# A change to a kernel

A Trainium2 kernel in Tile. Each change is traced through the code before it is run; then its result is given, and at the end why.

## The reference

~~~python
import jax, jax.numpy as jnp
from jax import lax
import numpy as np
D_MODEL = 2048
BATCH = 1
SEQ = 1024
DEPTH = 1
DEC_BATCH = 8
DEC_SEQ = 16
PAST_LEN = 1024
CHUNK = 64
Q_BLOCK = 128
HEAD_DIM = 128
SB_HEADS = 8
RET_HEADS = 8
SB_WIDTH = SB_HEADS * HEAD_DIM
RET_WIDTH = RET_HEADS * HEAD_DIM
MIX_WIDTH = SB_WIDTH + RET_WIDTH
IN_WIDTH = 4 * SB_WIDTH + 4 * RET_WIDTH
ROPE_BASE = 10000.0
EPS = 1e-6
kernel_name = "sandwich_hymba_stickbreak_retention_step"
def rms_norm(x, g):
    xf = x.astype(jnp.float32)
    y = xf * lax.rsqrt(jnp.mean(xf * xf, axis=-1, keepdims=True) + EPS)
    return (y * g.astype(jnp.float32)).astype(x.dtype)
def head_rms_norm(o, g, dtype):
    b, t, h, d = o.shape
    of = o.astype(jnp.float32)
    y = of * lax.rsqrt(jnp.mean(of * of, axis=-1, keepdims=True) + EPS)
    y = y.reshape(b, t, h * d) * g.astype(jnp.float32)
    return y.astype(dtype)
def rope(x, pos):
    half = HEAD_DIM // 2
    inv = ROPE_BASE ** (-jnp.arange(half, dtype=jnp.float32) / half)
    ang = pos.astype(jnp.float32)[:, None] * inv[None, :]
    cos = jnp.cos(ang)[None, :, None, :]
    sin = jnp.sin(ang)[None, :, None, :]
    xf = x.astype(jnp.float32)
    x1, x2 = xf[..., :half], xf[..., half:]
    out = jnp.concatenate([x1 * cos - x2 * sin, x1 * sin + x2 * cos], axis=-1)
    return out.astype(x.dtype)
def project(h, w_in, pos):
    b, t, _ = h.shape
    p = jnp.einsum('btd,de->bte', h, w_in)
    widths = [SB_WIDTH] * 4 + [RET_WIDTH] * 4
    splits = list(np.cumsum(widths)[:-1])
    q_sb, k_sb, v_sb, gate_sb, q_r, k_r, v_r, gate_r = jnp.split(p, splits, axis=-1)
    heads = lambda a, nh: a.reshape(b, t, nh, HEAD_DIM)
    q_sb, k_sb, v_sb = heads(q_sb, SB_HEADS), heads(k_sb, SB_HEADS), heads(v_sb, SB_HEADS)
    q_r = rope(heads(q_r, RET_HEADS), pos)
    k_r = rope(heads(k_r, RET_HEADS), pos) * (HEAD_DIM ** -0.5)
    v_r = heads(v_r, RET_HEADS)
    return q_sb, k_sb, v_sb, gate_sb, q_r, k_r, v_r, gate_r
def stick_breaking_block(q, k, v, q_start):
    tq, tk = q.shape[1], k.shape[1]
    z = jnp.einsum('bqhd,bkhd->bhqk', q.astype(jnp.float32), k.astype(jnp.float32)) * (HEAD_DIM ** -0.5)
    q_pos = q_start + jnp.arange(tq)
    k_pos = jnp.arange(tk)
    strict = (k_pos[None, :] < q_pos[:, None])[None, None]
    log_beta = jax.nn.log_sigmoid(z)
    log_keep = jnp.where(strict, jax.nn.log_sigmoid(-z), 0.0)
    later = lax.cumsum(log_keep, axis=3, reverse=True) - log_keep
    a = jnp.where(strict, jnp.exp(log_beta + later), 0.0)
    return jnp.einsum('bhqk,bkhd->bqhd', a.astype(v.dtype), v)
def retention_chunk(q, k, v, s, log_gamma):
    n = q.shape[1]
    idx = jnp.arange(n, dtype=jnp.float32)
    lg = log_gamma[:, None]
    decay_read = jnp.exp(lg * (idx + 1.0))
    decay_write = jnp.exp(lg * (jnp.float32(n) - 1.0 - idx))
    intra = jnp.exp(lg[:, :, None] * jnp.abs(idx[:, None] - idx[None, :]))
    qf, kf, vf = q.astype(jnp.float32), k.astype(jnp.float32), v.astype(jnp.float32)
    sf = s.astype(jnp.float32)
    scores = jnp.einsum('bihd,bjhd->bhij', qf, kf) * intra[None]
    o = jnp.einsum('bhij,bjhe->bihe', scores, vf)
    o = o + jnp.einsum('bihd,bhde->bihe', qf, sf) * decay_read.T[None, :, :, None]
    s_new = sf * jnp.exp(lg * jnp.float32(n))[None, :, :, None] + jnp.einsum('bjhd,hj,bjhe->bhde', kf, decay_write, vf)
    return o.astype(v.dtype), s_new.astype(s.dtype)
def retention_prompt(q, k, v, s0, log_gamma):
    b, t, h, d = q.shape
    nc = t // CHUNK
    to_chunks = lambda a: a.reshape(b, nc, CHUNK, h, d).transpose(1, 0, 2, 3, 4)
    def step(s, qkv):
        qc, kc, vc = qkv
        o, s = retention_chunk(qc, kc, vc, s, log_gamma)
        return s, o
    s_fin, o = lax.scan(step, s0, (to_chunks(q), to_chunks(k), to_chunks(v)))
    return o.transpose(1, 0, 2, 3, 4).reshape(b, t, h, d), s_fin
def merge(o_sb, o_r, gate_sb, gate_r, g_sb, g_r, w_out):
    y_sb = head_rms_norm(o_sb, g_sb, gate_sb.dtype) * jax.nn.silu(gate_sb)
    y_r = head_rms_norm(o_r, g_r, gate_r.dtype) * jax.nn.silu(gate_r)
    y = jnp.concatenate([y_sb, y_r], axis=-1)
    return jnp.einsum('bte,ed->btd', y, w_out)
def setup_inputs(seed: int = 0) -> dict:
    key = jax.random.key(seed)
    ks = jax.random.split(key, 11)
    f32 = jnp.float32
    nrm = jax.random.normal
    return {
        "x_prompt": nrm(ks[0], (BATCH, SEQ, D_MODEL), f32),
        "x_sample": nrm(ks[1], (DEC_BATCH, DEC_SEQ, D_MODEL), f32),
        "cache_sb_k": nrm(ks[2], (DEPTH, DEC_BATCH, PAST_LEN, SB_HEADS, HEAD_DIM), f32),
        "cache_sb_v": nrm(ks[3], (DEPTH, DEC_BATCH, PAST_LEN, SB_HEADS, HEAD_DIM), f32),
        "state_ret": nrm(ks[4], (DEPTH, DEC_BATCH, RET_HEADS, HEAD_DIM, HEAD_DIM), f32),
        "norm_pre": 1.0 + 0.05 * nrm(ks[5], (DEPTH, D_MODEL), f32),
        "w_in": nrm(ks[6], (DEPTH, D_MODEL, IN_WIDTH), f32) * (D_MODEL ** -0.5),
        "sb_head_norm": 1.0 + 0.05 * nrm(ks[7], (DEPTH, SB_WIDTH), f32),
        "ret_head_norm": 1.0 + 0.05 * nrm(ks[8], (DEPTH, RET_WIDTH), f32),
        "w_out": nrm(ks[9], (DEPTH, MIX_WIDTH, D_MODEL), f32) * (MIX_WIDTH ** -0.5),
        "norm_post": 1.0 + 0.05 * nrm(ks[10], (DEPTH, D_MODEL), f32),
    }
def reference(x_prompt, x_sample, cache_sb_k, cache_sb_v, state_ret,
              norm_pre, w_in, sb_head_norm, ret_head_norm, w_out, norm_post):
    log_gamma = jnp.log(1.0 - 2.0 ** (-5.0 - jnp.arange(RET_HEADS, dtype=jnp.float32)))
    t_p = x_prompt.shape[1]
    t_s = x_sample.shape[1]
    past = cache_sb_k.shape[2]
    pos_p = jnp.arange(t_p, dtype=jnp.int32)
    pos_s = past + jnp.arange(t_s, dtype=jnp.int32)
    xp, xs = x_prompt, x_sample
    kp_l, vp_l, sp_l, ks_l, vs_l, ss_l = [], [], [], [], [], []
    for l in range(DEPTH):
        h = rms_norm(xp, norm_pre[l])
        q_sb, k_sb, v_sb, gate_sb, q_r, k_r, v_r, gate_r = project(h, w_in[l], pos_p)
        blocks = []
        for i0 in range(0, t_p, Q_BLOCK):
            i1 = min(i0 + Q_BLOCK, t_p)
            blocks.append(stick_breaking_block(q_sb[:, i0:i1], k_sb[:, :i1], v_sb[:, :i1], i0))
        o_sb = jnp.concatenate(blocks, axis=1)
        s0 = jnp.zeros((xp.shape[0], RET_HEADS, HEAD_DIM, HEAD_DIM), state_ret.dtype)
        o_r, s_p = retention_prompt(q_r, k_r, v_r, s0, log_gamma)
        out = merge(o_sb, o_r, gate_sb, gate_r, sb_head_norm[l], ret_head_norm[l], w_out[l])
        xp = xp + rms_norm(out, norm_post[l])
        kp_l.append(k_sb)
        vp_l.append(v_sb)
        sp_l.append(s_p)
        h = rms_norm(xs, norm_pre[l])
        q_sb, k_sb, v_sb, gate_sb, q_r, k_r, v_r, gate_r = project(h, w_in[l], pos_s)
        k_all = jnp.concatenate([cache_sb_k[l].astype(k_sb.dtype), k_sb], axis=1)
        v_all = jnp.concatenate([cache_sb_v[l].astype(v_sb.dtype), v_sb], axis=1)
        o_sb = stick_breaking_block(q_sb, k_all, v_all, past)
        o_r, s_s = retention_chunk(q_r, k_r, v_r, state_ret[l], log_gamma)
        out = merge(o_sb, o_r, gate_sb, gate_r, sb_head_norm[l], ret_head_norm[l], w_out[l])
        xs = xs + rms_norm(out, norm_post[l])
        ks_l.append(k_sb)
        vs_l.append(v_sb)
        ss_l.append(s_s)
    return (xp, xs, jnp.stack(kp_l), jnp.stack(vp_l), jnp.stack(sp_l),
            jnp.stack(ks_l), jnp.stack(vs_l), jnp.stack(ss_l))
_drawn_inputs = setup_inputs
def setup_inputs(seed=0):
    import zlib
    import numpy as np
    out = dict(_drawn_inputs(seed))
    spreads = {}
    factors = {}
    for name, (base, spread) in spreads.items():
        noise = np.random.default_rng([zlib.crc32(name.encode()), seed]).standard_normal(out[name].shape)
        drawn = base * np.exp(spread * noise) if base else spread * noise
        out[name] = __import__('jax').numpy.asarray(drawn.astype(out[name].dtype))
    for name, factor in factors.items():
        out[name] = (out[name] * factor).astype(out[name].dtype)
    return out
~~~

## The kernel

This version passes the check below. Parts that the changes do not touch are left out, as marked.

~~~python
import math
from contextlib import ExitStack, nullcontext
import concourse.bass as bass
import concourse.tile as tile
from concourse import mybir
from concourse._compat import with_exitstack
from concourse.masks import make_identity
F32 = mybir.dt.float32
F32R = mybir.dt.float32r
AF = mybir.ActivationFunctionType
ALU = mybir.AluOpType
PSUM = bass.MemoryType.PSUM
DRAM = bass.MemoryType.DRAM
P = 128
D = 2048
KT = D // P
H = 8
# ... lines 18 to 20 left out
PT = 8
NT = PT + 1
SAMPLE = PT
WQ = 4
# ... lines 25 to 29 left out
D_REST = 8
# ... lines 31 to 34 left out
L_STEP = (46, 46)
# ... lines 36 to 42 left out
V_BUFS = 6
D_RET = (7, 6)
D_RO = (32, 30)
D_RI = (30, 30)
D_TO = (40, 40)
D_TI = (30, 34)
D_KL = 29
# ... lines 50 to 56 stand in the diff
@with_exitstack
def tile_hybrid_step(
    ctx: ExitStack,
    tc: tile.TileContext,
    x_prompt,
# ... lines 62 to 83 left out
):
    nc = tc.nc
    GROUPS = (
        dict(tiles=(0, 1, 2, 3, SAMPLE), pieces=((0, 256), (256, 384))),
        dict(tiles=(4, 5, 6, 7), pieces=((0, 512),)),
# ... lines 89 to 97 left out
    def x_rows(t):
        return x_prompt[0, t * P : (t + 1) * P, :] if t < PT else xs_flat
    def y_rows(t):
        return y_prompt[0, t * P : (t + 1) * P, :] if t < PT else ys_flat
    const = ctx.enter_context(tc.tile_pool(name="const", bufs=1))
    scr = ctx.enter_context(tc.tile_pool(name="scr", bufs=1, space=DRAM))
    mp = ctx.enter_context(tc.tile_pool(name="mp", bufs=1))
    wp = ctx.enter_context(tc.tile_pool(name="wp", bufs=4))
    accp = ctx.enter_context(tc.tile_pool(name="accp", bufs=2, space=PSUM))
# ... lines 107 to 110 left out
    dec = const.tile([P, H, 8], F32, name="dec")
    gains = const.tile([P, 2, H], F32, name="gains")
    NB_TOK = GROUPS[1]["n"]
    s_h = scr.tile([P, KT, NB_TOK], F32, name="s_h")
    s_k = [scr.tile([P, NB_TOK], F32, name=f"s_k{h}") for h in range(H)]
    s_v = [scr.tile([P, 4, P], F32, name=f"s_v{h}") for h in range(H)]
    s_S = [scr.tile([P, P], F32, name=f"s_S{h}") for h in range(H)]
    s_ys = scr.tile([P, H, P], F32, name="s_ys")
    s_y = [scr.tile([P, 2 * H, g["n"]], F32, name=f"s_y{i}") for i, g in enumerate(GROUPS)]
    s_t = [scr.tile([P, H, 4, 512], F32, name=f"s_t{u}") for u in range(2)]
    s_sum = {n: scr.tile([P, H, 512], F32, name=f"s_{n}") for n in ("S1", "S2", "s3", "s4")}
    s_raw = scr.tile([P, 4, 512], F32, name="s_raw")
    ssq_s = const.tile([P, 4], F32, name="ssq_s")
    def split(hi, lo, src):
        nc.scalar.activation(hi, src, AF.Copy)
        nc.vector.tensor_tensor(lo, src, hi.bitcast(F32), ALU.subtract)
    def inv_rms(pool, ssq, n, name):
        shape = list(ssq.shape)
        v = pool.tile(shape, F32, name=f"{name}v")
        r = pool.tile(shape, F32, name=f"{name}r")
        u = pool.tile(shape, F32, name=f"{name}u")
        nc.vector.tensor_scalar(v, ssq, 1.0 / n, EPS, ALU.mult, ALU.add)
        nc.scalar.activation(r, v, AF.Sqrt)
        nc.vector.reciprocal(r, r)
        nc.vector.tensor_tensor(u, r, r, ALU.mult)
        nc.vector.tensor_tensor(u, u, v, ALU.mult)
# ... lines 137 to 142 left out
    product = [None]
    AFTER = mybir.DependencyInfo(mybir.DependencyClass.NoSync, mybir.DependencyReason.DATA)
    def place(inst):
        if product[0] is not None:
            tc.add_manual_dep(inst.ins, product[0].ins.name, AFTER, reason="placed behind a product")
    class Job:
        def __init__(self, steps, after=0):
            self.steps, self.at, self.done = steps, clock[0] + after, False
            jobs.append(self)
    def tick():
        clock[0] += 1
        for job in jobs:
            if job.at <= clock[0]:
                wait = next(job.steps, None)
                jobs.remove(job)
                if wait is None:
                    job.done = True
                else:
                    job.at = clock[0] + wait
                    jobs.append(job)
                return
    def drain(job):
        while job is not None and not job.done:
            tick()
    def moving_part(pool, n, q):
        return [pool.tile([P, WQ, n], F32R, name=f"m{s}{q}", tag=f"m{s}{q}") for s in "hl"]
    def moving(pool, n):
        return [list(x) for x in zip(*(moving_part(pool, n, q) for q in range(KT // WQ)))]
    def load_block(main, k, at, src):
        q, j = divmod(k, WQ)
        for o, m, ap in src(k):
            place(nc.sync.dma_start(main[1][q][:, j, at + o : at + o + m].bitcast(F32), ap))
    def cut_part(main, q, at, n):
        for j in range(0, WQ, 2):
            hi, lo = (x[q][:, j : j + 2, at : at + n] for x in main)
            place(nc.scalar.activation(hi, lo.bitcast(F32), AF.Copy))
            nc.vector.tensor_tensor(lo, lo.bitcast(F32), hi.bitcast(F32), ALU.subtract)
    FULL = "rq rk rv rg ret q k v sg", "rq rk rg ret q k sg"
    order = {
        0: [(step, h) for h in range(H) for step in FULL[h % 2].split()],
        1: [
            (s[:-1], int(s[-1]))
# ... lines 185 to 191 stand in the diff
    TOGETHER = {(0, "k", 7): ("sg",), (1, "rq", 0): ("rk", "rg", "k"), (1, "rg", 7): ("sg",)}
    REFILL = {
        0: {5: (("load", 0), ("load", 1)), 6: (("split", 0),), 7: (("split", 1),)},
        1: {2: (("load", 2),), 4: (("load", 3),), 6: (("split", 2),), 7: (("split", 3),)},
        2: {5: (("load", 0),), 6: (("load", 1),), 7: (("split", 0),)},
        3: {0: (("split", 1),), 1: (("load", 2),), 2: (("load", 3),)},
    }
    COLUMN = {"q": 0, "k": 1, "v": 2, "sg": 3, "rq": 4, "rk": 5, "rv": 6, "rg": 7}
    col = lambda i, h: i * H * P + h * P
    def column_load(name, k0, k, col, width):
        def load():
            wr = wp.tile([P, k, width], F32, name=name, tag="wr")
            rows = slice(k0 * P, (k0 + k) * P)
# ... lines 205 to 222 left out
    def projection_loads(step, h):
        if step == "x":
            return [both_load(k, col(COLUMN["v"], h)) for k in range(KT)]
        at = col(COLUMN[step], h)
        if step in ("v", "rv"):
# ... lines 228 to 231 left out
    for gi in range(2):
        skip = []
        for step, h in order[gi][1 - gi :]:
            if step == "ret" or (step, h) in skip:
                continue
            group = (step,) + TOGETHER.get((gi, step, h), ())
            skip += [(other, h) for other in group[1:]]
            loads = [projection_loads(other, h) for other in group]
            if len(group) == 1:
                to_load += loads[0]
# ... lines 242 to 248 stand in the diff
            return panel_load(rows, c * 512, 512)
        def load():
            wr = wp.tile([P, 512], F32, name="wrt", tag="wr")
            last_load[0] = nc.sync.dma_start(wr, s_t[u][:, k, "5674".index(name), :])
            return wr
        return load
    for half, u, names in UNITS:
        for name in names:
            to_load += [mixed_load(name, u, half * H // 2 + j) for j in range(H // 2)]
    def take_w():
        return to_load.pop(0)()
    def load_w(first=None, part=range(KT // WQ)):
        for w in part:
            wr = first[w]() if first else take_w()
            wh = wp.tile([P, WQ, P], F32R, name="wh", tag="wh")
            wl = wp.tile([P, WQ, P], F32R, name="wl", tag="wl")
            split(wh, wl, wr)
            yield w, wh, wl
    def products(mov, acc, pieces, w, wh, wl):
        hi, lo = mov
        for j in range(WQ):
            for n, (lhs, rhs) in enumerate(((wh, hi), (wh, lo), (wl, hi))):
                for a, (o, m) in zip(acc, pieces):
                    last = nc.tensor.matmul(
# ... lines 273 to 285 left out
        for w, wh, wl in load_w():
# ... lines 287 to 305 left out
        run.update(after=main, load=begin, split=lambda q: cut_part(main, q, 0, n))
    def project_rows(g, mov, dst, off):
        hi, lo = mov
        nt = len(g["tiles"])
        banks = [
            accp.tile([P, 2, 2 * P], F32, name=f"accn{b}", tag=f"acc{b % 2}") for b in range((nt + 1) // 2)
        ]
# ... lines 313 to 333 left out
        for b, bank in enumerate(banks):
# ... lines 335 to 339 left out
        hi, lo = mov
        banks = [accp.tile([P, 512], F32, name=f"accx{t}", tag=f"acc{1 - t // 2}") for t in range(4)]
# ... lines 342 to 355 left out
    with ExitStack() as s1:
        tp = s1.enter_context(tc.tile_pool(name="tp", bufs=1))
        ep = s1.enter_context(tc.tile_pool(name="ep", bufs=1))
        def evac_split(acc, hi, lo, off=0):
# ... lines 360 to 382 left out
        pair = {}
# ... lines 384 to 396 left out
        with tc.tile_pool(name="p0", bufs=2) as p0, tc.tile_pool(name="p0s", bufs=1) as p0s, tc.tile_pool(
            name="p0p", bufs=4, space=PSUM
        ) as p0p:
# ... lines 400 to 406 left out
                ssq = p0.tile([P, 1], F32, name="ssq", tag="ssq")
# ... lines 408 to 466 left out
                    hs = p0s.tile([P, KT, P], F32, name="hs", tag="hs")
# ... lines 468 to 480 left out
            drain(job)
# ... lines 482 to 485 left out
        ip = late.enter_context(tc.tile_pool(name="ip", bufs=1))
        psz = s1.enter_context(tc.tile_pool(name="psz", bufs=2, space=PSUM))
        psa = s1.enter_context(tc.tile_pool(name="psa", bufs=1, space=PSUM))
        psd = s1.enter_context(tc.tile_pool(name="psd", bufs=1, space=PSUM))
# ... lines 490 to 494 left out
        def turn_out(src, tag, q=nc.gpsimd):
# ... lines 496 to 505 left out
        def turn_in(s, raw, q=nc.sync):
# ... lines 507 to 540 left out
        begun = set()
        class Out:
            def __init__(self, nt, tag):
                self.nt = nt
                self.o = op.tile([P, nt, P], F32, name=tag, tag=tag, bufs=1)
                self.ssq = op.tile([P, nt], F32, name="ssq2", tag="ssq2", bufs=3)
            def done(self, i):
                sq = op.tile([P, P], F32, name="sq", tag="sq", bufs=1)
                nc.scalar.activation(sq, self.o[:, i, :], AF.Square, accum_out=self.ssq[:, i : i + 1])
            def finish(self, b, h, gates, gate, dst, sums=0):
                rs = inv_rms(op, self.ssq, P, "o")
                nc.vector.tensor_tensor(
                    self.o, self.o, rs.unsqueeze(2).to_broadcast([P, self.nt, P]), ALU.mult
                )
                flat = self.o.rearrange("p k d -> p (k d)")
                s = turn_out(flat, f"s_o{b}_{h}_{self.nt}")
                yield D_TO[phase[0]]
                turn_in(s, flat)
                yield D_TI[phase[0]]
                while gate not in gates:
                    yield 3
                gT = gates[gate]
                n = self.nt * P
                for k in range(self.nt):
                    c = slice(k * P, (k + 1) * P)
                    blk = op.tile([P, P], F32, name="oT", tag="oT", bufs=1)
                    untangle(blk, flat[:, c])
# ... lines 568 to 584 stand in the diff
            gi = phase[0]
            kinds = "psr" if tiles[0] else "pcd"
            rows = {}
            made = []
            def scores(i, s, w):
                n = (tiles[i] + 1) * P
                if s == 0:
                    rows[i] = row_tiles(n, kinds[i % 3])
                kp, be = rows[i]
# ... lines 594 to 613 left out
            banks = {}
            def values(i, j0, j1):
# ... lines 616 to 619 left out
                at = rows[i][0][:, : (t + 1) * P].rearrange("p (k q) -> p k q", q=P)
# ... lines 621 to 630 left out
            for i, t in enumerate(tiles):
                at = i * L_STEP[gi]
# ... lines 633 to 638 left out
                cut = 4 if t > 4 else t + 1
# ... lines 640 to 769 left out
                ps = psz.tile([P, 512], F32, name="rs", tag="z")
# ... lines 771 to 852 left out
        def ret_branch(gi, g, h, ret):
            rq, rk = ret["rq"], ret["rk"]
# ... lines 855 to 859 left out
            raw = out.o.rearrange("p k d -> p (k d)")
# ... lines 861 to 873 left out
        def sb_branch(gi, tiles, h, q2, keys, kT, rest, ks):
# ... lines 875 to 894 left out
            out = yield from stick_breaking(tiles, h, q2, keys, rest)
            vn = rest["vn"]
            nc.scalar.dma_start(
                v_prompt[0, 0, tiles[0] * P : (tiles[0] + 4) * P, h, :].rearrange("(t p) d -> p t d", p=P),
                vn[:, off : off + 4, :],
            )
# ... lines 901 to 907 stand in the diff
            def __init__(self, gi, h, last):
                self.gi, self.h, self.last = gi, h, last
                self.rest, self.ret = {}, {}
                self.sb_job = self.ret_job = self.sg_acc = self.q2 = self.k2 = None
                self.g = GROUPS[gi]
                self.tiles = self.g["tiles"][:4]
                self.sample = takes_sample(gi, h)
                self.pieces = WITH_SAMPLE if self.sample else PROMPT_ONLY
            def rows_of(self, acc):
                return [(a, o, min(m, NB_TOK - o)) for a, (o, m) in acc]
            def drain_last(self, kind):
                if self.last:
                    drain(getattr(self.last, kind + "_job"))
                    drain({"sb": self.last.rest, "ret": self.last.ret}[kind]["end"])
            def do_rq(self):
                if (self.gi, "rq", self.h) in TOGETHER:
                    banks = [accp.tile([P, 512], F32, name="acc", tag=f"acc{i}") for i in (0, 0, 1, 1)]
                    done = self.end_rq, self.end_rk, self.end_rg, self.end_k
# ... lines 926 to 928 left out
            def end_rq(self, acc):
                if self.last:
                    drain(self.last.ret_job)
# ... lines 932 to 937 left out
            def do_rv(self):
                pair["r"] = ep.tile([P, 5, 2, P], F32, name="rv", tag="rv")
                project_rows(self.g, mov, pair["r"], 0)
            def do_rg(self):
                if (self.gi, "rg", self.h) in TOGETHER:
# ... lines 943 to 946 left out
                    banks = [acc_banks(self.pieces) for _ in range(2)]
# ... lines 948 to 950 left out
            def end_rg(self, acc):
                self.drain_last("ret")
                self.ret["rg"] = gate(acc, "rg")
            def do_ret(self):
                if self.gi == 0 or self.h % 2 or self.h == 0:
                    self.ret["rv"] = pair["r"][:, :, self.h % 2, :]
                self.ret_job = Job(ret_branch(self.gi, self.g, self.h, self.ret), D_NAT[phase[0]])
            def do_q(self):
                nonlocal ip
                acc = project(self.pieces, mov)
                while self.last and "scored" not in self.last.rest:
                    tick()
                if (self.gi, self.h) == (1, 0):
                    drain(self.last.sb_job)
# ... lines 965 to 973 stand in the diff
                    drain(run["dec"])
                    qs = kq.tile([P, P], F32, name="qs", tag="qs")
                    nc.scalar.activation(qs, acc[1][0][:, 2 * P : 3 * P], AF.Copy)
                    run["dec"] = Job(decode(self.h, qs, self.rest), D_DEC)
                if self.k2:
                    self.start_sb()
            def do_k(self):
                if (self.gi, "k", self.h) in TOGETHER:
                    replace_operand(
                        NB_TOK,
# ... lines 984 to 987 left out
                    banks = [acc_banks(self.pieces) for _ in range(2)]
# ... lines 989 to 1005 left out
                self.k2 = [kq.tile([P, NB_TOK], F32R, name=f"k{c}", tag=f"k{c}") for c in "hl"]
# ... lines 1007 to 1009 left out
            def start_sb(self):
# ... lines 1011 to 1014 left out
                    old = [ip.tile([P, NB_TOK], F32R, name=f"kp{c}", tag=f"kold{c}") for c in "hl"]
                    split(*old, kp)
                    keys = [old, self.k2]
                last = self.last
# ... lines 1019 to 1024 left out
            def do_v(self):
                if self.last:
                    drain(self.last.sb_job)
                pair["s"] = ip.tile([P, 5 + 3 * self.gi, 2, P], F32, name="vn", tag="vn")
                project_rows(self.g, mov, pair["s"], 4 * self.gi)
                self.own_v()
            def do_x(self):
                banks = project_both(mov)
                drain(self.last.sb_job)
# ... lines 1034 to 1046 left out
            def do_sg(self):
# ... lines 1048 to 1051 left out
                sg = ep.tile([P, NB_TOK], F32, name="sg", tag="sg")
                for a, o, m in self.rows_of(acc):
                    gated(sg[:, o : o + m], a[:, :m])
                if self.sample:
                    drain(ends["d"])
# ... lines 1057 to 1060 left out
        run = {"dec": None}
        last = None
        mix = {}
        def sample_out(mov):
            for q in range(4):
                src = s_ys[:, WQ * q : WQ * q + WQ, :] if q < 2 else s_y[0][:, WQ * q : WQ * q + WQ, NB_TOK:]
# ... lines 1067 to 1071 left out
            hi, lo = mov
            for c in range(4):
                bank = psd.tile([P, 512], F32, name="sao", tag="pd")
                for k in range(KT):
                    wr = panel_load(k, c * 512, 512)()
                    wh = wp.tile([P, 512], F32R, name="who", tag="wh")
                    wl = wp.tile([P, 512], F32R, name="wlo", tag="wl")
# ... lines 1079 to 1085 left out
                raw = run["tq"].tile([P, 512], F32, name="raw", tag="raw")
                nc.scalar.activation(raw, bank, AF.Square, accum_out=ssq_s[:, c : c + 1])
                nc.vector.tensor_copy(raw, bank)
                nc.gpsimd.dma_start(s_raw[:, c, :], raw)
                yield D_SO
        def column_sums():
            for u in range(2):
                for k in range(H):
                    r = run["tq"].tile([P, 2, 2, 512], F32, name="tr", tag="tr")
                    t = run["tq"].tile([P, 4, 512], F32, name="ts", tag="ts")
                    for d in range(2):
                        rows = slice((d * H + k) * P, (d * H + k + 1) * P)
# ... lines 1098 to 1168 stand in the diff
                load_rope(gi)
            phase[0] = gi
            heads = []
            for h in range(H):
                heads.append(Head(gi, h, last))
                last = heads[-1]
            if gi == 0:
                heads[0].ret.update(zip(("rq", "rk", "rg"), first))
            for step, h in order[gi][4 - 4 * gi :]:
# ... lines 1178 to 1208 stand in the diff
            n = given[t, c] = given.get((t, c), 0) + 1
            end = n == (2 if t >= 4 and c % 2 == 0 else 4)
            if n == 1:
                nc.scalar.activation(o, bank, AF.Copy)
            elif end and t >= 4:
                nc.vector.scalar_tensor_tensor(o, bank, -1.0, o, ALU.mult, ALU.subtract)
            else:
                nc.vector.tensor_tensor(o, bank, o, ALU.add)
            if end:
                sq = rp.tile([P, 512], F32, name="sq3", tag="sq3")
                nc.scalar.activation(sq, o, AF.Square, accum_out=ssq[:, t, c : c + 1])
                nc.vector.tensor_tensor(o, o, gpost[:, c * 512 : (c + 1) * 512], ALU.mult)
        def scale(t, c, rs):
            o = outs[t][c]
            cs = slice(c * 512, (c + 1) * 512)
            if added(t, c):
                nc.scalar.activation(o, o, AF.Copy, scale=rs)
# ... lines 1226 to 1256 stand in the diff
            nc.vector.scalar_tensor_tensor(u, u, 3.0, r, ALU.add, ALU.mult)
            return u
        def finish_first():
            tot = rp.tile([P, 4], F32, name="tot")
            nc.vector.tensor_reduce(tot, ssq[:, 0:4], mybir.AxisListType.X, ALU.add)
            rs = inv_rms(rp, tot, D, "out")
            yield 2
            for t in range(4):
                for c in range(4):
                    scale(t, c, rs[:, t : t + 1])
                    yield 4
        def finish_sample():
            v = rp.tile([P, 1], F32, name="sv")
            nc.vector.tensor_reduce(v, ssq_s, mybir.AxisListType.X, ALU.add)
# ... lines 1271 to 1277 stand in the diff
                yield
# ... lines 1279 to 1297 stand in the diff
                else:
                    banks[name] = chain
                for combo in due.pop(step, ()):
                    cut(combo)
                x1, x2 = 2 * u, 2 * u + 1
                to = {"1": (0, x1), "2": (0, x1), "6": (0, x2), "3": (0, x2), "7": (4, x2), "5": (4, x2), "4": (4, x1)}
# ... lines 1304 to 1343 stand in the diff
_INS = [
    "x_prompt", "x_sample", "cache_sb_k", "cache_sb_v", "state_ret", "norm_pre", "w_in",
    "sb_head_norm", "ret_head_norm", "w_out", "norm_post",
]
_OUTS = [
    (1, PT * P, D), (NB, DS, D), (1, 1, PT * P, H, P), (1, 1, PT * P, H, P), (1, 1, H, P, P),
    (1, NB, DS, H, P), (1, NB, DS, H, P), (1, NB, H, P, P),
# ... lines 1351 to 1388 left out
def kernel(**inputs):
# ... lines 1390 to 1395 left out
    args = [
        nc.dram_tensor(n, a.shape, mybir.dt.from_np(a.dtype), kind="ExternalInput").ap()
        for n, a in data.items()
    ]
    for i, shape in enumerate(_OUTS):
        args.append(nc.dram_tensor(f"out_{i}", shape, F32, kind="ExternalOutput").ap())
# ... lines 1402 to 1405 left out
~~~

## The check

Each version is built for the chip and then run in the instruction-level simulator with its race detector on. The run must end, and the outputs must be finite and agree with the reference within bounds. A version can fail by a data race, a semaphore race, a deadlock, NaN or inf, wrong values, a read of memory that it has not written, or a refusal by the build. The simulator fills memory that was never written with NaN and refuses most reads of bytes that still belong to an earlier tile. Tile gives a tile its slot at its first write; tiles of one tag take their slots in the order in which the code first writes them, while other ready work may be reordered; a deadlock over slots is found when the kernel is built.

## Change 1, to the kernel above

~~~diff
--- before.py
+++ after.py
@@ -50,7 +50,7 @@
 D_LATE = 28
 D_FIN = 4
 D_SO = 25
-D_CS = 56
+D_CS = 14
 EPS = 1e-6
 SCALE = 1.0 / math.sqrt(P)
 LOG_GAMMA = [math.log(1.0 - 2.0 ** (-5.0 - h)) for h in range(H)]
@@ -185,7 +185,7 @@
             for s in (
                 "rq0 rk0 rg0 k0 rv0 ret0 q0 v0 sg0 rq1 rk1 ret1 rg1 q1 k1 sg1 rq2 rk2 ret2 rg2 q2 k2 x2 sg2 "
                 "rq3 rk3 ret3 rg3 q3 k3 sg3 rq4 rk4 ret4 rg4 q4 k4 x4 sg4 rq5 rk5 ret5 q5 k5 rg5 sg5 "
-                "rq6 rk6 ret6 q6 k6 x6 sg6 rq7 q7 k7 rg6 rk7 ret7 rg7 sg7"
+                "rq6 rk6 ret6 q6 k6 x6 sg6 q7 k7 rq7 rg6 rk7 ret7 rg7 sg7"
             ).split()
         ],
     }
@@ -242,7 +242,7 @@
             else:
                 for half in (slice(0, 2), slice(2, 4)):
                     to_load += [load for one in loads for load in one[half]]
-    UNITS = tuple(zip((0, 0, 1, 1), (0, 1, 0, 1), ("1265734",) * 3 + ("1265374",)))
+    UNITS = tuple(zip((0, 0, 1, 1), (0, 1, 0, 1), ("1625734", "1265734", "1265734", "1265374")))
     def mixed_load(name, u, k):
         if name in "123":
             rows, c = {"1": (k, 2 * u), "2": (H + k, 2 * u), "3": (H + k, 2 * u + 1)}[name]
@@ -568,17 +568,11 @@
                     nc.vector.scalar_tensor_tensor(
                         gT[:, c], blk, gains[:, b, h : h + 1], gT[:, c], ALU.mult, ALU.mult
                     )
-                if dst is not None:
-                    nc.gpsimd.dma_start(dst, gT[:, :n])
+                nc.gpsimd.dma_start(dst, gT[:, :n])
                 if sums:
-                    while not run["rows"].done:
-                        yield 3
-                    for name in ("S1", "S2", "s4") if b else ("S1", "s3", "S2", "s4"):
-                        fresh = name == "S1" and h not in begun
-                        begun.add(h)
-                        nc.gpsimd.dma_start(
-                            s_sum[name][:, h, :], gT[:, :n], **({} if fresh else dict(accum_op=ALU.add))
-                        )
+                    more = dict(accum_op=ALU.add) if h in begun else {}
+                    begun.add(h)
+                    nc.gpsimd.dma_start(s_sum["S1"][:, h, :], gT[:, :n], **more)
         def z_pieces(n):
             return [(s, min(512, n - s)) for s in range(0, n, 512)]
         def stick_breaking(tiles, h, q2, keys, rest):
@@ -901,7 +895,7 @@
             if gi == 0:
                 nc.scalar.dma_start(v_sample[0].rearrange("b t h d -> (b t) h d")[:, h, :], vn[:, 4, :])
                 nc.scalar.dma_start(s_v[h], vn[:, :4, :])
-            rest["end"] = Job(out.finish(0, h, rest, "sg", None if gi else s_y[0][:, h, : 4 * P], gi), 2)
+            rest["end"] = Job(out.finish(0, h, rest, "sg", s_y[gi][:, h, : 4 * P], gi), 2)
         def finished(job, end):
             return lambda: job is None or job.done and end["end"].done
         class Head:
@@ -965,9 +959,8 @@
                     drain(run["dec"])
                     late.close()
                     ip = s1.enter_context(tc.tile_pool(name="ip2", bufs=1))
-                    run["tq"] = s1.enter_context(tc.tile_pool(name="tq", bufs=1))
+                    run["tq"] = ctx.enter_context(tc.tile_pool(name="tq", bufs=1, side="right"))
                     run["sums"] = Job(column_sums(), 2 * D_LATE)
-                    run["rows"] = Job(row_sums(self.last), 2)
                 self.q2 = [kq.tile([P, NB_TOK], F32R, name=f"q{c}", tag=f"q{c}") for c in "hl"]
                 evac_split(acc, *self.q2)
                 if self.sample:
@@ -1098,71 +1091,77 @@
                         place(nc.sync.dma_start(
                             r[:, d], w_out[0, rows, u * 1024 : u * 1024 + 1024].rearrange("p (c e) -> p c e", c=2)
                         ))
-                    yield D_CS
-                    place(nc.vector.tensor_tensor(t[:, 0], r[:, 0, 0], r[:, 0, 1], ALU.subtract))
-                    nc.vector.scalar_tensor_tensor(t[:, 1], t[:, 0], -1.0, r[:, 1, 1], ALU.mult, ALU.subtract)
-                    yield D_CS // 7
-                    place(nc.vector.tensor_tensor(t[:, 2], r[:, 1, 1], r[:, 0, 1], ALU.subtract))
-                    nc.vector.scalar_tensor_tensor(t[:, 3], t[:, 1], -1.0, r[:, 1, 0], ALU.mult, ALU.subtract)
-                    yield D_CS // 7
+                    yield 2 * D_CS
+                    for i, (x, y) in enumerate(((r[:, 0, 0], r[:, 0, 1]), (t[:, 0], r[:, 1, 1]), (r[:, 1, 1], r[:, 0, 1]), (t[:, 1], r[:, 1, 0]))):
+                        if i % 2:
+                            place(nc.vector.scalar_tensor_tensor(t[:, i], x, -1.0, y, ALU.mult, ALU.subtract))
+                        else:
+                            place(nc.vector.tensor_tensor(t[:, i], x, y, ALU.subtract))
+                        yield D_CS
                     place(nc.gpsimd.dma_start(s_t[u][:, k], t))
-                    yield D_CS
-        def row_sums(last):
-            while not all("end" in x and x["end"].done for x in (last.rest, last.ret)):
-                yield 3
-            for name in ("s3", "S2", "s4"):
-                for q in range(2):
-                    hs = slice(q * H // 2, (q + 1) * H // 2)
-                    place(nc.gpsimd.dma_start(s_sum[name][:, hs, :], s_y[0][:, hs, :NB_TOK]))
-                    yield D_TI[1]
-            for q in range(2):
-                hs, hr = (slice(d * H + q * H // 2, d * H + (q + 1) * H // 2) for d in range(2))
-                place(nc.gpsimd.dma_start(s_sum["s4"][:, hs, :], s_y[0][:, hr, :NB_TOK], accum_op=ALU.add))
+                    yield 2 * D_CS
+        def row_sums(q):
+            hs, hr = (slice(d * H + q * H // 2, d * H + (q + 1) * H // 2) for d in range(2))
+            for name, first, more in (
+                ("S2", s_sum["S1"][:, hs, :], s_y[0][:, hs, :NB_TOK]),
+                ("s3", s_y[0][:, hs, :NB_TOK], s_y[1][:, hs, :]),
+                ("s4", s_sum["S2"][:, hs, :], s_y[0][:, hr, :NB_TOK]),
+            ):
+                place(nc.gpsimd.dma_start(s_sum[name][:, hs, :], first))
+                yield D_TI[1]
+                place(nc.gpsimd.dma_start(s_sum[name][:, hs, :], more, accum_op=ALU.add))
                 yield D_TI[1]
         def fill(name, pair, q, queue):
             h0, h1 = slice(q * H // 2, (q + 1) * H // 2), slice(H + q * H // 2, H + (q + 1) * H // 2)
             mix[name] = pair
-            src = {"a11": (0, h0), "a12": (0, h1), "a22": (1, h1)}.get(name)
-            src = s_y[src[0]][:, src[1], :NB_TOK] if src else s_sum[name][:, h0, :]
-            queue.dma_start(pair[1][:, :, :NB_TOK].bitcast(F32), src)
+            src = {"a11": s_y[0][:, h0], "a12": s_y[0][:, h1], "a22": s_y[1][:, h1]}
+            src = src[name] if name in src else s_sum[name][:, h0]
+            queue.dma_start(pair[1][:, :, :NB_TOK].bitcast(F32), src[:, :, :NB_TOK])
         def cut(name):
             for j in range(0, WQ, 2):
                 hi, lo = (x[:, j : j + 2, :NB_TOK] for x in mix[name])
                 nc.scalar.activation(hi, lo.bitcast(F32), AF.Copy)
                 nc.vector.tensor_tensor(lo, lo.bitcast(F32), hi.bitcast(F32), ALU.subtract)
-        SLOT = ("a11", "a12", "S2", "S1")
+        SLOT = ("a11", "S2", "a12", "S1")
         USES = {"1": "a11", "2": "a12", "6": "S2", "5": "S1", "7": "s3", "3": "s4", "4": "a22"}
-        def mixed_product(name, banks, ticks, refill={}, outer=False, done=None):
-            hi, lo = mix[USES[name]]
-            blocks = []
-            def one(k, p):
-                wh, wl = blocks[k]
-                ts = slice(p * P, (p + 1) * P)
-                for n, (a, b) in enumerate(((hi, wh), (hi, wl), (lo, wh))):
-                    product[0] = nc.tensor.matmul(
-                        banks[p], a[:, k, ts], b,
-                        start=(name in "125" and k == 0 and n == 0), stop=(k == H // 2 - 1 and n == 2),
-                        skip_group_check=True,
-                    )
-                    for _ in range(ticks):
-                        tick()
-                if done and k == H // 2 - 1:
-                    done(p)
+        def mixed_blocks(refill={}, keep=None):
             for k in range(H // 2):
                 wr = take_w()
                 for act, q in refill.get(k, ()):
                     run[act](q)
-                wh = wp.tile([P, 512], F32R, name="wh3", tag="wh")
-                wl = wp.tile([P, 512], F32R, name="wl3", tag="wl")
+                if keep:
+                    wh, wl = (x[:, k] for x in keep)
+                else:
+                    wh = wp.tile([P, 512], F32R, name="wh3", tag="wh")
+                    wl = wp.tile([P, 512], F32R, name="wl3", tag="wl")
                 split(wh, wl, wr)
-                blocks.append((wh, wl))
-                if not outer:
-                    for p in range(4):
-                        one(k, p)
-            if outer:
+                yield wh, wl
+        def mixed_step(name, k, p, bank, block):
+            hi, lo = mix[USES[name]]
+            wh, wl = block
+            ts = slice(p * P, (p + 1) * P)
+            for n, (a, b) in enumerate(((hi, wh), (hi, wl), (lo, wh))):
+                product[0] = nc.tensor.matmul(
+                    bank, a[:, k, ts], b,
+                    start=(name in "125" and k == 0 and n == 0), stop=(k == H // 2 - 1 and n == 2),
+                    skip_group_check=True,
+                )
+                tick()
+        def mixed_product(name, banks, done, refill={}):
+            for k, block in enumerate(mixed_blocks(refill)):
                 for p in range(4):
-                    for k in range(H // 2):
-                        one(k, p)
+                    mixed_step(name, k, p, banks[p], block)
+                    if k == H // 2 - 1:
+                        done(p)
+        def mixed_last(two, banks, done):
+            kept = [mp.tile([P, 4, 512], F32R, name=f"w{x}", tag=f"m{x}2") for x in "hl"]
+            blocks = [list(mixed_blocks()), list(mixed_blocks(keep=kept))]
+            for p, q in ((0, None), (1, 0), (2, 1), (3, 2), (None, 3)):
+                for name, w, tile_at in zip(two, blocks, (p, q)):
+                    if tile_at is not None:
+                        for k in range(H // 2):
+                            mixed_step(name, k, tile_at, banks[tile_at], w[k])
+                        done(name, tile_at)
         for gi in range(2):
             if gi:
                 mov = run["after"]
@@ -1178,31 +1177,48 @@
                 if (gi, step, h) == (1, "rg", 2):
                     drain(ends["d"])
                     run["ys"] = Job(sample_out(mov), 2)
+                if (gi, step, h) == (1, "rk", 6):
+                    run["rows"] = Job(row_sums(0), 2)
                 if (gi, step, h) == (1, "rg", 7):
+                    drain(run["rows"])
                     drain(run["ys"])
                     drain(run["sums"])
                 getattr(heads[h], "do_" + step)()
         def four(pool):
             return [pool.tile([P, 512], F32, name="a3", tag=f"acc{n % 2}") for n in range(4)]
+        outs = [[None] * 4 for _ in range(PT)]
         chain = four(accp)
-        mixed_product("1", chain, 1, REFILL[3])
+        def first_done(c):
+            kept = run["tq"].tile([P, 4, 512], F32, name=f"o{c}", tag=("tr", "ts")[c])
+            def done(p):
+                outs[p][c] = kept[:, p]
+                nc.scalar.activation(kept[:, p], chain[p], AF.Copy)
+            return done
+        for c, name in enumerate("16"):
+            for combo in (("a12",) if c else ()):
+                cut(combo)
+            mixed_product(name, chain, first_done(c), {} if c else REFILL[3])
         for kind in ("ret", "sb"):
             drain(getattr(last, kind + "_job"))
             drain({"sb": last.rest, "ret": last.ret}[kind]["end"])
         drain(run["dec"])
         drain(ends["d"])
     with ExitStack() as s3:
+        rp = s3.enter_context(tc.tile_pool(name="rp", bufs=1))
+        for c in (2, 3):
+            for t in range(PT):
+                outs[t][c] = rp.tile([P, 512], F32, name=f"o{t}_{c}")
         c3 = s3.enter_context(tc.tile_pool(name="c3", bufs=1))
-        rp = s3.enter_context(tc.tile_pool(name="rp", bufs=1))
         accq = s3.enter_context(tc.tile_pool(name="accq", bufs=2, space=PSUM))
-        for name in ("s3", "a22"):
-            pair3 = [c3.tile([P, H // 2, NB_TOK], F32R, name=f"{name}{c}") for c in "hl"]
+        for c, name in ((1, "s3"), (0, "a22")):
+            pair3 = [c3.tile([P, H // 2, NB_TOK], F32R, name=f"{name}{x}") for x in "hl"]
             fill(name, pair3, 0, nc.gpsimd)
+            for t in range(4, PT):
+                outs[t][c] = c3.tile([P, 512], F32, name=f"o{t}_{c}")
         gpost = c3.tile([P, D], F32, name="gpost")
         place(nc.gpsimd.dma_start(gpost, norm_post[0].partition_broadcast(P)))
-        outs = [[rp.tile([P, 512], F32, name=f"o{t}_{c}") for c in range(4)] for t in range(PT)]
         ssq = rp.tile([P, PT, 4], F32, name="ssq3")
-        given = {}
+        given = {(t, c): 1 for t in range(4) for c in range(2)}
         xrs = {}
         def give(t, c, bank):
             o = outs[t][c]
@@ -1226,31 +1242,29 @@
                 acc = nc.gpsimd.dma_start(y_rows(t)[:, cs], o, accum_op=ALU.add)
                 tc.add_manual_dep(acc.ins, xs_given[t].ins.name, SYNC, reason="adds to what was copied")
             else:
-                nc.vector.scalar_tensor_tensor(o, o, rs, xrs[t][:, c - 2, :], ALU.mult, ALU.add)
+                nc.vector.scalar_tensor_tensor(o, o, rs, xrs[t, c // 2][:, c % 2 * 512 : (c % 2 + 1) * 512], ALU.mult, ALU.add)
                 nc.sync.dma_start(y_rows(t)[:, cs], o)
         def added(t, c):
-            return t < 4 or c < 2
+            return c < 2 and t < 6
         xs_given = {}
         SYNC = mybir.DependencyInfo(mybir.DependencyClass.Sync, mybir.DependencyReason.DATA)
         def give_x():
-            for t in range(PT):
-                part = x_rows(t) if added(t, 3) else x_rows(t)[:, :1024]
-                to = y_rows(t) if added(t, 3) else y_rows(t)[:, :1024]
-                xs_given[t] = nc.gpsimd.dma_start(to, part)
+            for t in range(6):
+                xs_given[t] = nc.scalar.dma_start(y_rows(t)[:, :1024], x_rows(t)[:, :1024])
                 place(xs_given[t])
                 yield 24
-        def rest_of(c):
-            v = rp.tile([P, 4], F32, name="most")
-            w = rp.tile([P, 4], F32, name="mostw")
-            nc.vector.tensor_reduce(v, ssq[:, 4:8, 0:2], mybir.AxisListType.X, ALU.add)
-            nc.vector.tensor_tensor(w, v, ssq[:, 4:8, c], ALU.add)
+        def rest_of():
+            w = rp.tile([P, 4], F32, name="most")
+            nc.vector.tensor_reduce(w, ssq[:, 4:8, 0:2], mybir.AxisListType.X, ALU.add)
             nc.vector.tensor_scalar(w, w, -4.0 / D, -4.0 * EPS, ALU.mult, ALU.add)
             return w
+        def more_of(t, c):
+            w = rest[0][:, t - 4 : t - 3]
+            nc.vector.scalar_tensor_tensor(w, ssq[:, t, c : c + 1], -4.0 / D, w, ALU.mult, ALU.add)
         def last_scale(t, c):
-            v, r, u = (rp.tile([P, 1], F32, name=f"last{x}", tag=f"last{x}", bufs=2) for x in "vru")
-            nc.vector.scalar_tensor_tensor(
-                v, ssq[:, t, c : c + 1], -4.0 / D, rest[0][:, t - 4 : t - 3], ALU.mult, ALU.add
-            )
+            r, u = (rp.tile([P, 1], F32, name=f"last{x}", tag=f"last{x}", bufs=2) for x in "ru")
+            v = rest[0][:, t - 4 : t - 3]
+            more_of(t, c)
             nc.scalar.activation(r, v, AF.Sqrt, scale=-1.0)
             nc.vector.reciprocal(r, r)
             nc.vector.scalar_tensor_tensor(u, r, r, v, ALU.mult, ALU.mult)
@@ -1271,7 +1285,7 @@
             rs = inv_rms(rp, v, D, "smp")
             for c in range(4):
                 cs = slice(c * 512, (c + 1) * 512)
-                raw = rp.tile([P, 512], F32, name="rawc", tag="rawc")
+                raw = run["tq"].tile([P, 512], F32, name="rawc", tag="raw")
                 xr = rp.tile([P, 512], F32, name="xrc", tag="xrc")
                 place(nc.gpsimd.dma_start(raw, s_raw[:, c, :]))
                 place(nc.gpsimd.dma_start(xr, xs_flat[:, cs]))
@@ -1279,19 +1293,22 @@
                 nc.vector.tensor_tensor(raw, raw, gpost[:, cs], ALU.mult)
                 nc.vector.scalar_tensor_tensor(raw, raw, rs, xr, ALU.mult, ALU.add)
                 nc.gpsimd.dma_start(ys_flat[:, cs], raw)
-                yield
         rest = [None]
-        due = {1: ["S2"], 2: ["S1"], 3: ["s3"], 4: ["a22"]}
+        due = {2: ["S1"], 4: ["s3"], 5: ["a22"]}
         step = 0
         sample = finish_sample()
         for n, (half, u, names) in enumerate(UNITS):
             final = n == 3
+            if n == 0:
+                job = Job(row_sums(1), 100)
+            if n == 1:
+                drain(job)
             if n == 2:
                 given_x = Job(give_x(), 2)
             pools = (accp, accq) if n % 2 == 0 else (accq, accp)
             banks = {}
             for name in names:
-                if step:
+                if step > 1:
                     banks[name] = (
                         four(pools[name in "25"]) if name in "125" else banks["1" if name in "674" else "5"]
                     )
@@ -1304,40 +1321,45 @@
                 base, c = to[name]
                 def done(p):
                     give(base + p, c, banks[name][p])
-                    if final and name == "4":
-                        t = 4 + p
+                def last_done(name, p):
+                    t = 4 + p
+                    c = {"7": x2, "4": x1}[name]
+                    give(t, c, banks["1"][p])
+                    if name == "7":
+                        more_of(t, c)
+                    else:
                         u_ = last_scale(t, c)
                         for cc in (2, 0, 3, 1):
                             scale(t, cc, u_)
-                if step:
-                    mixed_product(name, banks[name], 1, outer=final and name == "4", done=done)
-                else:
-                    for p in range(4):
-                        done(p)
+                if final and name == "7":
+                    mixed_last("74", banks["1"], last_done)
+                    break
+                if step > 1:
+                    mixed_product(name, banks[name], done)
                 if final and name == "3":
                     firsts = Job(finish_first(), 2)
-                if final and name == "7":
-                    rest[0] = rest_of(x2)
-                if n == 2:
-                    next(sample, None)
-                    next(sample, None)
+                if final and name == "1":
+                    rest[0] = rest_of()
                 used = USES[name]
                 if name == "2":
                     fill("s4", mix["a12"], half, nc.gpsimd)
-                    due.setdefault(step + 2, []).append("s4")
+                    due.setdefault(step + 3, []).append("s4")
                 elif name == "3" and not final:
                     fill("a12", mix["s4"], half if u == 0 else 1, nc.gpsimd)
                     due.setdefault(step + 2, []).append("a12")
                 elif (half, u) == (0, 1):
                     fill(used, mix[used], 1, nc.gpsimd)
                     due.setdefault(step + 2, []).append(used)
-                if final and name == "1":
-                    for i, tag in enumerate(("mh0", "ml0")):
-                        xr = mp.tile([P, 2, 2, 512], F32, name="xr", tag=tag)
-                        for j in range(2):
-                            t = 4 + 2 * i + j
-                            nc.gpsimd.dma_start(xr[:, j], x_rows(t)[:, 1024:].rearrange("p (c e) -> p c e", c=2))
-                            xrs[t] = xr[:, j]
+                if final and name in "165":
+                    at = "165".index(name)
+                    halves = [[(0, 1), (1, 1)], [(2, 1), (3, 1)]], [[(4, 1), (5, 1)], [(6, 1), (7, 1)]], [[(6, 0), (7, 0)]]
+                    for x, tokens in zip("hl", halves[at]):
+                        xr = mp.tile([P, 2, 1024], F32, name="xr", tag=f"m{x}{(0, 1, 3)[at]}")
+                        for j, (t, half_x) in enumerate(tokens):
+                            nc.gpsimd.dma_start(xr[:, j], x_rows(t)[:, half_x * 1024 : half_x * 1024 + 1024])
+                            xrs[t, half_x] = xr[:, j]
+                if final:
+                    next(sample, None)
                 if final and name == "6":
                     drain(given_x)
                 step += 1
~~~

### Trace

**Step 1. The diff in order.**
- `D_CS` goes from 56 to 14. It sets the pacing of `column_sums`.
- Order list: `rq7` moves behind `q7 k7`.
- `UNITS`: the first unit becomes "1625734".
- `finish`: always stores to `dst`; only S1 is accumulated.
- `sb_branch`: `dst` becomes `s_y[gi][:, h, : 4 * P]`.
- `do_q`: `tq` moves to `ctx` on the right side; the job `run["rows"]` leaves.
- `column_sums`: same four ops in a loop. `row_sums(q)`: half by half.
- `SLOT` becomes a11, S2, a12, S1. `mixed_product` is split up and `mixed_last` is new (tags `mh2`, `ml2`).
- Main loop: `row_sums(0)` at (1, rk, 6), drained at (1, rg, 7).
- Products "1" and "6" now run inside `s1`, kept in `tq` tags `tr` and `ts`.
- Outputs are spread over `rp`, `c3` and `tq`; residuals go to `mp` tags.
- `added`, `give_x`, `rest_of`, `more_of`, `finish_sample` and the unit loop change.

**Step 2. `column_sums`.** Does the loop compute the old values? i=0: r00−r01. i=1: −t0−r11. i=2: r11−r01. i=3: −t1−r10. These are the old four, all SBUF fp32 on VectorE, and all of `t` is written before `place(nc.gpsimd.dma_start(s_t[u][:, k], t))`. Ticks per block are 28+56+28=112, less than the old 128, and `drain(run["sums"])` still precedes "6".

**Step 3. Order of head 7.** `do_q` for head 7 spins on `"scored" not in self.last.rest`. Can that spin for ever? Head 6's `k6`, `x6` and `sg6` all precede `q7`, so its keys, values and gate exist. `end_rq` later drains head 6's `ret_job`; that job does not wait for the gate `rg6`, only its end does, and `rg6` comes before `drain_last("ret")` of `rg7`. The loads are built from the same `order`, so panels match steps. Lines 1011-1024 of `start_sb` are left out in part; nothing printed makes a circle.

**Step 4. Sums.** Old values: S1 = sb+ret, S2 = a11+sb+ret, s3 = a11+sb, s4 = a11+a12+sb+ret. New: S2 = S1 + `s_y[0][:, hs]`; s3 = `s_y[0][:, hs]` + `s_y[1][:, hs]`; s4 = S2 + `s_y[0][:, hr]`. Equal apart from rounding order. The accumulating DMAs sit on gpsimd, as the Trainium skill's DMA page demands. That page also warns that an accumulate beside another access of the same bytes loses writes unless the earlier completion is awaited; here source and destination are Tile DRAM tiles, so copy, accumulate and the S2 read are chained by tracked dependencies.

Are heads 0..3 all traced when `row_sums(0)` starts at (1, rk, 6)? `end_rg` of head 4 drains head 3's ret end. The `sg` drain for the sb side, which likely covers head 3's end, lies in lines left out; `do_x` of head 4 drains head 3's `sb_job`, and head 3 is three heads back. `s_y[1][:, hs]` is now written through `s_y[gi]`.

`if dst is not None` is gone: the only printed None was the sb one. `fill("a22")` reads `s_y[1][:, h1]`, so the ret call must already give a destination; its line is left out.

For q=1, `Job(row_sums(1), 100)` starts after both ends of head 7 are drained, and `drain(job)` at n=1 precedes every half-1 fill.

**Step 5. First products.** SLOT 1 is S2, loaded by REFILL[2] k=6, after `drain(run["rows"])`; split 1 occurs at k=0 of product "1". Load 2 (a12) and load 3 (S1, heads 0..3) follow at k=1 and k=2. a12 is cut before "6", S1 through `due[2]`. All cuts precede uses: "2" at step 2, "5" at step 3.

"6" accumulates onto `chain` without start (`name in "125"`), as 1+6 did before. `first_done` copies `chain[p]` after the last k; Tile orders the next matmul behind that read. `given` starts at 1 for t<4, c<2, matching the skipped gives.

**Step 6. Later cuts and banks.** Unit 0: 1→0, 6→1, 2→2, 5→3, 7→4, 3→5, 4→6. s4 is filled after step 2, due 5, used at 5. s3 due 4, used 4; a22 due 5, used 6. Units 1 and 2: "2" at 8 and 15, due 11 and 18, used at 12 and 19. Unit 3: "2" at 22, due 25, and "3" is step 25, with cuts before the product. a12 refills after 5, 12, 19 are due 7, 14, 21. None falls on 26, the break step.

PSUM: "2" and "5" of unit 0 take `accq`, while `chain` holds `accp`; unit 1 starts with `accq`, released after "3". Four plus four banks, full 2 KiB each.

**Step 7. `mixed_last`.** Does holding blocks deadlock? Product 7 holds four `wh` and four `wl`, exactly bufs=4. Product 4 uses `kept` on `mh2`/`ml2`, which held a12/s4; s4's last read is "3", already issued. `wr` is freed by each split. Loads pop 7 then 4, matching "1265374". Trips: (0,None) 7 on tile 0; (1,0) 7 on tile 1, then 4 on tile 0; last (None,3). Each bank sees 7, its give, then 4.

**Step 8. Scaling.** `rest_of` at final "1" reads `ssq[:,4:8,0:2]`, complete after unit 2. `more_of(t,3)` follows the fourth give of column 3; `last_scale` adds column 2 after its second give. So `v` equals the old −4(mean+EPS), and is only read afterwards.

**Step 9. Residuals.** Non-added pairs: c≥2 for all t, needing keys (0..7,1); c<2 for t=6,7, needing (6,0),(7,0). `halves` supplies exactly these. Slots: after "1" tag 0 (a11), after "6" tag 1 (S2), after "5" tag 3 (S1), each past its last product. `give_x` covers t<6, columns 0..1023, matching `added`; it moved to the scalar queue, but each accumulate has the Sync edge to `xs_given[t]`, drained at "6" before "3" starts `finish_first`.

**Step 10. Sample output.** One yield per c means five `next` calls. Could one be missing? In the final unit 1, 2, 6, 5, 3 each call it, and 7 breaks: exactly five, the fifth storing c=3. The `raw` tag of `tq` was last used by `sample_out`, drained earlier.

**Step 11. Space.** Old tail: rp 64 KiB outs + 2 `rawc`, c3 40, together 106. New: rp 32, c3 32+16+8=56, `tq` 8+8+2=18, together 106 KiB. Small tiles shrink. While `s1` is open, `tq` only changes side. Since `tq` must outlive `s1`, the right side keeps the left stack order.

**Step 12. Weighing.** No fault was met. The riskiest new access is product "6" reading S2 inside `s1`, closed by `drain(run["rows"])` before the load. Remaining doubt lies in left-out lines (ret destination, the `sg` drain) and the right-side pool. The forecast is a pass.

Verdict before the run: it passes the check (chance of passing: 80 in 100).

### Result

The version passed the check. It also gave the right result on a Trainium2 chip.

## Why change 1 passed

A near version produced NaN or inf:

~~~text
output 0 (1, 1024, 2048): relative error 8.059e-07 (under 2e-2 is asked for); farthest at (0, 853, 1583): 2.2297515869140625 for 2.229745388031006
output 1 (8, 16, 2048): relative error nan (under 2e-2 is asked for); farthest at (0, 0, 1536): nan for 1.1324412822723389; 65536 of 262144 elements are not finite
output 2 (1, 1, 1024, 8, 128): relative error 5.379e-07 (under 2e-2 is asked for); farthest at (0, 0, 790, 0, 116): -3.5266034603118896 for -3.5265986919403076
output 3 (1, 1, 1024, 8, 128): relative error 5.375e-07 (under 2e-2 is asked for); farthest at (0, 0, 347, 2, 67): 3.5511562824249268 for 3.5511515140533447
[cut]
~~~

From that version to this one (the hunks that bear on the fault; 8 others are left out):

~~~diff
--- before.py
+++ after.py
@@ -1289,5 +1294,4 @@
                 nc.vector.scalar_tensor_tensor(raw, raw, rs, xr, ALU.mult, ALU.add)
                 nc.gpsimd.dma_start(ys_flat[:, cs], raw)
-                yield
         rest = [None]
         due = {2: ["S1"], 4: ["s3"], 5: ["a22"]}
@@ -1318,15 +1322,23 @@
                 def done(p):
                     give(base + p, c, banks[name][p])
-                    if final and name == "4":
-                        t = 4 + p
+                def last_done(name, p):
+                    t = 4 + p
+                    c = {"7": x2, "4": x1}[name]
+                    give(t, c, banks["1"][p])
+                    if name == "7":
+                        more_of(t, c)
+                    else:
                         u_ = last_scale(t, c)
                         for cc in (2, 0, 3, 1):
                             scale(t, cc, u_)
+                if final and name == "7":
+                    mixed_last("74", banks["1"], last_done)
+                    break
                 if step > 1:
-                    mixed_product(name, banks[name], 1, outer=final and name == "4", done=done)
+                    mixed_product(name, banks[name], done)
                 if final and name == "3":
                     firsts = Job(finish_first(), 2)
-                if final and name == "7":
-                    rest[0] = rest_of(x2)
+                if final and name == "1":
+                    rest[0] = rest_of()
                 used = USES[name]
                 if name == "2":
@@ -1339,12 +1351,12 @@
                     fill(used, mix[used], 1, nc.gpsimd)
                     due.setdefault(step + 2, []).append(used)
-                if final and name in "16":
-                    q = "16".index(name)
-                    for i, x in enumerate("hl"):
-                        xr = mp.tile([P, 2, 1024], F32, name="xr", tag=f"m{x}{q}")
-                        for j in range(2):
-                            t = 4 * q + 2 * i + j
-                            nc.gpsimd.dma_start(xr[:, j], x_rows(t)[:, 1024:])
-                            xrs[t] = xr[:, j]
+                if final and name in "165":
+                    at = "165".index(name)
+                    halves = [[(0, 1), (1, 1)], [(2, 1), (3, 1)]], [[(4, 1), (5, 1)], [(6, 1), (7, 1)]], [[(6, 0), (7, 0)]]
+                    for x, tokens in zip("hl", halves[at]):
+                        xr = mp.tile([P, 2, 1024], F32, name="xr", tag=f"m{x}{(0, 1, 3)[at]}")
+                        for j, (t, half_x) in enumerate(tokens):
+                            nc.gpsimd.dma_start(xr[:, j], x_rows(t)[:, half_x * 1024 : half_x * 1024 + 1024])
+                            xrs[t, half_x] = xr[:, j]
                 if final:
                     next(sample, None)
~~~

The easiest place to break is the pacing of `finish_sample`, a generator that runs only when `next(sample, None)` is called.

In this version each of its four trips has one `yield`, between the loads and the store. Call 1 loads column block 0, and each of calls 2 to 4 stores one block and loads the next. Call 5 stores block 3. The last unit is "1265374": "1", "2", "6", "5" and "3" each reach `next(sample, None)`, and "7" leaves through `break`. Five calls meet a need of five. The line that keeps it right is the removed trailing `yield`.

The near version still had that `yield`, so eight calls were needed to store all four blocks. It had no `break`, so seven products gave seven calls: calls 2, 4 and 6 stored blocks 0 to 2, and call 7 only loaded block 3. Its `nc.gpsimd.dma_start(ys_flat[:, cs], raw)` was never traced. The message fits: of the outputs shown only output 1 is bad, 65536 elements are 128 rows by 512 columns, and the farthest index is column 1536, the start of block 3. The code gives the count; the simulator's NaN fill of unwritten memory gives the symptom.

The trace in hindsight. The forecast was right. Step 10 decides it: "exactly five, the fifth storing c=3" recounts correctly, and it is the very count that the near version missed. The counts in step 2 (112 against 128), step 6 (steps 5, 12, 19 and due 7, 14, 21) and step 11 (106 KiB on both sides) also recount.

Step 12 named the S2 read as the riskiest access instead, though step 10 had already closed the real one.

Steps 3, 4 and 5 rest partly on left-out lines: `start_sb`, the ret destination and `sg` drain, and where REFILL[2] is used. Step 11 guesses at the right-side pool. The pass settles these doubts for this version in the simulator, and its chip result was right too.

To carry over. When a change alters the yields of a hand-stepped generator or adds a `break` to the loop that steps it, count the `next` calls against the calls needed to reach the last store.
